# Most adaLN modulation matmuls moved out of the attention phase into layer 0's PEER query phase, with their weights streamed into a reused SBUF region

A Trainium2 kernel in raw Bass, reviewed for correctness before it was run.

## The reference

~~~python
import jax, jax.numpy as jnp
from jax import lax
import numpy as np
D_MODEL = 1024
BATCH = 1
SEQ = 128
DEPTH = 2
DEC_BATCH = 1
DEC_SEQ = 512
PAST_LEN = 128
GRID_W = 64
N_MIXERS = 2
N_ATTN_LAYERS = (DEPTH + N_MIXERS - 1) // N_MIXERS
N_POOL_LAYERS = DEPTH // N_MIXERS
N_HEADS = 8
N_KV_HEADS = 2
HEAD_DIM = 128
GROUP = N_HEADS // N_KV_HEADS
QKV_DIM = (N_HEADS + 2 * N_KV_HEADS) * HEAD_DIM
ROPE_AXIS_DIM = HEAD_DIM // 2
ROPE_THETA = 10000.0
Q_BLOCK = 128
POOL_WINDOWS = (2, 4, 8, 16)
N_POOL_GROUPS = 4
POOL_GROUP_DIM = D_MODEL // N_POOL_GROUPS
PEER_HEADS = 8
PEER_N_KEYS = 128
PEER_N_EXPERTS = PEER_N_KEYS * PEER_N_KEYS
PEER_TOPK = 16
PEER_QUERY_DIM = 256
PEER_HALF = PEER_QUERY_DIM // 2
PEER_BLOCK = 128
EPS = 1e-6
kernel_name = "hybrid_dit_gqa_pool_peer_step"
def rmsnorm(x, g):
    xf = x.astype(jnp.float32)
    y = xf * lax.rsqrt(jnp.mean(xf * xf, axis=-1, keepdims=True) + EPS)
    return y.astype(x.dtype) * g
def adaln(cond, w, b):
    m = jax.nn.silu(cond) @ w + b
    return jnp.split(m, 6, axis=-1)
def modulate(x, g, shift, scale):
    return rmsnorm(x, g) * (1.0 + scale) + shift
def grid_rope_tables(n):
    rows = n // GRID_W
    row = jnp.repeat(jnp.arange(rows), GRID_W).astype(jnp.float32)
    col = jnp.tile(jnp.arange(GRID_W), rows).astype(jnp.float32)
    half = ROPE_AXIS_DIM // 2
    inv = jnp.power(ROPE_THETA, -jnp.arange(half, dtype=jnp.float32) / half)
    ar = row[:, None] * inv[None, :]
    ac = col[:, None] * inv[None, :]
    return (jnp.cos(ar), jnp.sin(ar), jnp.cos(ac), jnp.sin(ac))
def rotate(x, cos, sin):
    half = x.shape[-1] // 2
    cos = cos[:, None, :].astype(x.dtype)
    sin = sin[:, None, :].astype(x.dtype)
    x1, x2 = x[..., :half], x[..., half:]
    return jnp.concatenate([x1 * cos - x2 * sin, x1 * sin + x2 * cos], axis=-1)
def apply_rope2d(x, tables):
    cr, sr, cc, sc = tables
    return jnp.concatenate([rotate(x[..., :ROPE_AXIS_DIM], cr, sr),
                            rotate(x[..., ROPE_AXIS_DIM:], cc, sc)], axis=-1)
def qkv_proj(h, w_qkv, q_g, k_g):
    b, s, _ = h.shape
    qkv = h @ w_qkv
    nq = N_HEADS * HEAD_DIM
    nk = N_KV_HEADS * HEAD_DIM
    q = qkv[..., :nq].reshape(b, s, N_HEADS, HEAD_DIM)
    k = qkv[..., nq:nq + nk].reshape(b, s, N_KV_HEADS, HEAD_DIM)
    v = qkv[..., nq + nk:].reshape(b, s, N_KV_HEADS, HEAD_DIM)
    return rmsnorm(q, q_g), rmsnorm(k, k_g), v
def block_attention(q, k, v):
    b, s = q.shape[:2]
    nb = s // Q_BLOCK
    qb = q.reshape(b, nb, Q_BLOCK, N_KV_HEADS, GROUP, HEAD_DIM).transpose(1, 0, 2, 3, 4, 5)
    scale = HEAD_DIM ** -0.5
    def one(qi):
        sc = jnp.einsum('bqkgd,btkd->bkgqt', qi, k).astype(jnp.float32) * scale
        p = jax.nn.softmax(sc, axis=-1).astype(v.dtype)
        return jnp.einsum('bkgqt,btkd->bqkgd', p, v)
    o = lax.map(one, qb)
    return o.transpose(1, 0, 2, 3, 4, 5).reshape(b, s, N_HEADS * HEAD_DIM)
def pool_mixer(h, w, scale):
    b, s, _ = h.shape
    hf = h.astype(jnp.float32)
    t = jnp.arange(s)
    outs = []
    for j, win in enumerate(POOL_WINDOWS):
        xg = hf[..., j * POOL_GROUP_DIM:(j + 1) * POOL_GROUP_DIM]
        cs = jnp.concatenate([jnp.zeros((b, 1, POOL_GROUP_DIM), jnp.float32), jnp.cumsum(xg, axis=1)], axis=1)
        lo = jnp.clip(t - win // 2, 0, s)
        hi = jnp.clip(t + win // 2, 0, s)
        mean = (cs[:, hi] - cs[:, lo]) / (hi - lo).astype(jnp.float32)[None, :, None]
        outs.append((mean - xg).astype(h.dtype) @ w[j])
    return jnp.concatenate(outs, axis=-1) * scale
def peer(h, wq, keys, u, v):
    b, s, d = h.shape
    x = h.reshape(-1, d)
    t = x.shape[0]
    q = (x @ wq).reshape(t, PEER_HEADS, 2, PEER_HALF)
    sc = jnp.einsum('thpc,hpnc->thpn', q, keys).astype(jnp.float32)
    s_top, i_top = lax.top_k(sc, PEER_TOPK)
    cand = (s_top[:, :, 0, :, None] + s_top[:, :, 1, None, :]).reshape(t, PEER_HEADS, PEER_TOPK * PEER_TOPK)
    cs, ci = lax.top_k(cand, PEER_TOPK)
    i1 = jnp.take_along_axis(i_top[:, :, 0], ci // PEER_TOPK, axis=-1)
    i2 = jnp.take_along_axis(i_top[:, :, 1], ci % PEER_TOPK, axis=-1)
    idx = i1 * PEER_N_KEYS + i2
    g = jax.nn.softmax(cs, axis=-1).astype(h.dtype)
    nb = t // PEER_BLOCK
    xb = x.reshape(nb, PEER_BLOCK, d)
    ib = idx.reshape(nb, PEER_BLOCK, PEER_HEADS, PEER_TOPK)
    gb = g.reshape(nb, PEER_BLOCK, PEER_HEADS, PEER_TOPK)
    def one(args):
        xi, ii, gi = args
        a = jnp.einsum('thkd,td->thk', u[ii], xi)
        act = jax.nn.gelu(a, approximate=False) * gi
        return jnp.einsum('thk,thkd->td', act, v[ii])
    out = lax.map(one, (xb, ib, gb))
    return out.reshape(b, s, d)
def setup_inputs(seed: int = 0) -> dict:
    key = jax.random.key(seed)
    ks = jax.random.split(key, 24)
    f32 = jnp.float32
    nrm = lambda k, shp: jax.random.normal(k, shp, f32)
    return {
        "x_prompt": nrm(ks[0], (BATCH, SEQ, D_MODEL)),
        "x_sample": nrm(ks[1], (DEC_BATCH, DEC_SEQ, D_MODEL)),
        "cache_k": nrm(ks[2], (DEC_BATCH, N_ATTN_LAYERS, PAST_LEN, N_KV_HEADS, HEAD_DIM)),
        "cache_v": nrm(ks[3], (DEC_BATCH, N_ATTN_LAYERS, PAST_LEN, N_KV_HEADS, HEAD_DIM)),
        "c": nrm(ks[4], (DEC_BATCH, D_MODEL)),
        "c_ctx": nrm(ks[5], (D_MODEL,)),
        "ada_w": nrm(ks[6], (DEPTH, D_MODEL, 6 * D_MODEL)) * (0.5 * D_MODEL ** -0.5),
        "ada_b": nrm(ks[7], (DEPTH, 6 * D_MODEL)) * 0.02,
        "norm_mix_g": 1.0 + 0.1 * nrm(ks[8], (DEPTH, D_MODEL)),
        "norm_ffn_g": 1.0 + 0.1 * nrm(ks[9], (DEPTH, D_MODEL)),
        "final_norm_g": 1.0 + 0.1 * nrm(ks[10], (D_MODEL,)),
        "attn_w_qkv": nrm(ks[11], (N_ATTN_LAYERS, D_MODEL, QKV_DIM)) * D_MODEL ** -0.5,
        "attn_q_norm_g": 1.0 + 0.1 * nrm(ks[12], (N_ATTN_LAYERS, HEAD_DIM)),
        "attn_k_norm_g": 1.0 + 0.1 * nrm(ks[13], (N_ATTN_LAYERS, HEAD_DIM)),
        "attn_w_o": nrm(ks[14], (N_ATTN_LAYERS, N_HEADS * HEAD_DIM, D_MODEL)) * (N_HEADS * HEAD_DIM) ** -0.5,
        "pool_w": nrm(ks[15], (N_POOL_LAYERS, N_POOL_GROUPS, POOL_GROUP_DIM, POOL_GROUP_DIM)) * POOL_GROUP_DIM ** -0.5,
        "pool_scale": 1.0 + 0.1 * nrm(ks[16], (N_POOL_LAYERS, D_MODEL)),
        "peer_wq": nrm(ks[17], (DEPTH, D_MODEL, PEER_HEADS * PEER_QUERY_DIM)) * D_MODEL ** -0.5,
        "peer_keys": nrm(ks[18], (DEPTH, PEER_HEADS, 2, PEER_N_KEYS, PEER_HALF)) * PEER_HALF ** -0.5,
        "peer_u": nrm(ks[19], (DEPTH, PEER_N_EXPERTS, D_MODEL)) * D_MODEL ** -0.5,
        "peer_v": nrm(ks[20], (DEPTH, PEER_N_EXPERTS, D_MODEL)),
    }
def reference(x_prompt, x_sample, cache_k, cache_v, c, c_ctx, ada_w, ada_b, norm_mix_g, norm_ffn_g,
              final_norm_g, attn_w_qkv, attn_q_norm_g, attn_k_norm_g, attn_w_o, pool_w, pool_scale,
              peer_wq, peer_keys, peer_u, peer_v):
    x = x_prompt
    new_k_list = []
    new_v_list = []
    for i in range(DEPTH):
        sh1, sc1, g1, sh2, sc2, g2 = adaln(c_ctx, ada_w[i], ada_b[i])
        h = modulate(x, norm_mix_g[i], sh1, sc1)
        j = i // N_MIXERS
        if i % N_MIXERS == 0:
            q, k, v = qkv_proj(h, attn_w_qkv[j], attn_q_norm_g[j], attn_k_norm_g[j])
            new_k_list.append(k)
            new_v_list.append(v)
            mix = block_attention(q, k, v) @ attn_w_o[j]
        else:
            mix = pool_mixer(h, pool_w[j], pool_scale[j])
        x = x + g1 * mix
        h = modulate(x, norm_ffn_g[i], sh2, sc2)
        x = x + g2 * peer(h, peer_wq[i], peer_keys[i], peer_u[i], peer_v[i])
    y_prompt = rmsnorm(x, final_norm_g)
    new_k = jnp.stack(new_k_list, axis=1)
    new_v = jnp.stack(new_v_list, axis=1)
    x = x_sample
    tables = grid_rope_tables(x_sample.shape[1])
    for i in range(DEPTH):
        sh1, sc1, g1, sh2, sc2, g2 = [m[:, None, :] for m in adaln(c, ada_w[i], ada_b[i])]
        h = modulate(x, norm_mix_g[i], sh1, sc1)
        j = i // N_MIXERS
        if i % N_MIXERS == 0:
            q, k, v = qkv_proj(h, attn_w_qkv[j], attn_q_norm_g[j], attn_k_norm_g[j])
            q = apply_rope2d(q, tables)
            k = apply_rope2d(k, tables)
            k_all = jnp.concatenate([cache_k[:, j], k], axis=1)
            v_all = jnp.concatenate([cache_v[:, j], v], axis=1)
            mix = block_attention(q, k_all, v_all) @ attn_w_o[j]
        else:
            mix = pool_mixer(h, pool_w[j], pool_scale[j])
        x = x + g1 * mix
        h = modulate(x, norm_ffn_g[i], sh2, sc2)
        x = x + g2 * peer(h, peer_wq[i], peer_keys[i], peer_u[i], peer_v[i])
    y_sample = rmsnorm(x, final_norm_g)
    return (y_prompt, y_sample, new_k, new_v)
_drawn_inputs = setup_inputs
def setup_inputs(seed=0):
    import zlib
    import numpy as np
    out = dict(_drawn_inputs(seed))
    spreads = {}
    factors = {'attn_q_norm_g': 2.679}
    for name, (base, spread) in spreads.items():
        noise = np.random.default_rng([zlib.crc32(name.encode()), seed]).standard_normal(out[name].shape)
        drawn = base * np.exp(spread * noise) if base else spread * noise
        out[name] = __import__('jax').numpy.asarray(drawn.astype(out[name].dtype))
    for name, factor in factors.items():
        out[name] = (out[name] * factor).astype(out[name].dtype)
    return out
~~~

## The kernel before

This version passed the check below.

Parts that the change does not touch are left out, as marked.

~~~python
from contextlib import ExitStack
import numpy as np
import concourse.bass as bass
from concourse import mybir
ALU = mybir.AluOpType
ACT = mybir.ActivationFunctionType
AX = mybir.AxisListType
F32 = mybir.dt.float32
U32 = mybir.dt.uint32
P = 128
D = 1024
K = D // P
DEPTH = 2
TS, TP = 512, 128
T = TS + TP
TILES = T // P
SEGS = ((0, TS), (TS, T))
NH, NKV, HD = 8, 2, 128
KT = (P + TS) // P
SCALE = HD ** -0.5
EPS = 1e-6
WINDOWS = (2, 4, 8, 16)
PH, NKEY, TOPK = 8, 128, 16
HP = 2 * PH
NE = NKEY * NKEY
CH = 512
NADA = 6 * D // CH
NMIX = 2 * D // CH
PAD = 8
PW = PAD + TS + 2 * PAD + TP + PAD
PSEG = ((PAD, PAD + TS), (3 * PAD + TS, 3 * PAD + T))
LOWEST = -3.0e38
RING = 4
ROWS = 8
ITERS = P // ROWS
GROUP = 4
GROUPS = NKEY // GROUP
ST = TS // P
TB = 64
HOT = 4
SLOTS = 4
TILE_ORDER = (TILES - 1,) + tuple(range(ST))
F32R = mybir.dt.float32r
O_C = 0
O_B = O_C + 2 * K
O_G = O_B + DEPTH * 6 * K
O_H = O_G + 5 * K
O_PS = O_H + 2
N_SMALL = O_PS + K
C_ID, C_ONE, C_ROT, C_IO = 0, P, 2 * P, 3 * P
N_CONST = 4 * P
ADA_FIRST = [(0, j) for j in range(NMIX)]
ADA_LATER = [(0, j) for j in range(NMIX, NADA)] + [(1, j) for j in range(NADA)]
def order_of_units():
    def ada(some, i):
        return ([(("ada",) + some[i], "A")] if i < len(some) else []) + ([(("adat",) + some[i - 1], "A")] if i else [])
    o = []
    for i in range(NMIX + 1):
        o += ada(ADA_FIRST, i)
    o += [(("norm", 0), "A")]
    for s in range(NH + NKV + 2):
        if s < NH + NKV:
            o.append((("proj", s), "A"))
        if 1 <= s < NH + NKV + 1:
            o.append((("hsum", s - 1), "A"))
        if s >= 2:
            o.append((("rot", s - 2), "D"))
    o += [(("v", t), "A") for t in range(TILES)]
    n_att = NH * TILES
    for n in range(n_att + 3):
        if n < n_att:
            o.append((("score", n), "A"))
        if n // 2 < len(ADA_LATER):
            o.append((("adat" if n % 2 else "ada",) + ADA_LATER[n // 2], "A"))
        if 2 <= n < n_att + 2:
            o.append((("pt", n - 2), "D"))
        if n >= 3 and (n - 3) % TILES == TILES - 1:
            o.append((("pv", (n - 3) // TILES), "A"))
    o += [(("wo", m), "D") for m in range(K)]
    for L in range(DEPTH):
        if L:
            o += [(("norm", 2), "A")]
            o += [(("pool", m), "D") for m in range(K)]
        o += [(("norm", 2 * L + 1), "A")]
        o += [(("wq", L, c), "A") for c in range(HP)]
        o += [(("htok", L), "A"), (("ob", L), "D")]
    o += [(("norm", 4), "A")]
    return o
def build(nc, ins, outs):
    xT_d, small_d, const_d, trig_d, inv_d, ck_d, cv_d, ada_d, qkv_d, wo_d, pw_d, wq_d, keys_d, u_d, v_d, uT_d = ins
    y_d, nk_d, nv_d = outs
    ORDER = order_of_units()
    A, Dn = {}, {}
    for name, cls in ORDER:
        table = A if cls == "A" else Dn
        table[name] = len(table)
    chunks = [(("ada",) + a, ("ada",) + a) for a in ADA_FIRST]
    chunks += [(("qkv", 0), ("proj", 3)), (("qkv", 1), ("proj", 7)), (("qkv", 2), ("v", TILES - 1))]
    chunks += [(("ada",) + a, ("ada",) + a) for a in ADA_LATER]
    chunks += [(("wo", 0), ("wo", 3)), (("wo", 1), ("wo", 7))]
    chunks += [(("wq", 0, i), ("wq", 0, 4 * i + 3)) for i in range(4)]
    chunks += [(("pool",), ("pool", K - 1))]
    chunks += [(("wq", 1, i), ("wq", 1, 4 * i + 3)) for i in range(4)]
    CN = {c[0]: n for n, c in enumerate(chunks)}
    with ExitStack() as ctx:
        def sb(name, shape, dt=F32, where=None):
            return (where or ctx).enter_context(nc.sbuf_tensor(name, shape, dt))
        def sem(name):
            return ctx.enter_context(nc.semaphore(name))
        bankA = [ctx.enter_context(nc.psum_tensor(f"bankA{i}", [P, 1024], F32)) for i in range(2)]
        bankD = [ctx.enter_context(nc.psum_tensor(f"bankD{i}", [P, 1024], F32)) for i in range(2)]
        gates_d = nc.dram_tensor("gates_scratch", [TS // TB, P, NKEY, TB], F32).ap()
        xT = sb("xT", [P, K, T])
        hT = sb("hT", [P, K, T])
        small = sb("small", [P, N_SMALL])
        const = sb("const", [P, N_CONST])
        epsb = sb("epsb", [P, 1])
        cs = sb("cs", [P, K, 2])
        mod = sb("mod", [P, DEPTH, 6, K, 2])
        amod = sb("amod", [P, DEPTH, 2, K, 2])
        idx = sb("idx", [P, P], U32)
        gate = sb("gate", [P, P])
# ... lines 123 to 130 left out
        with ExitStack() as front:
            std = sb("std", [P, T], where=front)
            keys = sb("keys", [P, HP, NKEY], where=front)
            adar = sb("adar", [2, 2, CH], where=front)
            with ExitStack() as att:
                trig = sb("trig", [P, 2, TS], where=att)
                kA = sb("kA", [P, NKV, KT * P], where=att)
                kP = sb("kP", [P, NKV, P], where=att)
                vA = sb("vA", [P, KT, NKV * HD], where=att)
                vP = sb("vP", [P, NKV * HD], where=att)
                PTp = sb("PTp", [P, 2, P], where=att)
                prob = sb("prob", [P, 2, KT * P], where=att)
                qraw = sb("qraw", [P, 2, T], where=att)
                hsq = sb("hsq", [P, 2, T], where=att)
                hstd = sb("hstd", [P, 2, T], where=att)
                qn = sb("qn", [P, 2, TS], where=att)
                ropes = sb("ropes", [P, 2, TS], where=att)
                smx = sb("smx", [P, 2, 4], where=att)
                with ExitStack() as wide:
                    qT = sb("qT", [P, HP, T], where=wide)
                    wch = sb("wch", [P, 2, K * CH], where=wide)
                    sq = sb("sq", [P, K, T], where=wide)
                with ExitStack() as gb:
                    pickT = sb("pickT", [P, 3, P], where=gb)
                    hot = sb("hot", [P, SLOTS, 2, HOT, P], where=gb)
                    gbuf = sb("gbuf", [P, 2, NKEY, TB], where=gb)
            QT, OT = qT[:, 0:NH, :], qT[:, NH:2 * NH, :]
            PT = sq[:, :, :].rearrange("p k t -> p (k t)").rearrange("p (b j q) -> p b j q", b=2, j=KT)
            with ExitStack() as rt:
                sc = sb("sc", [P, 2, TILES, NKEY], where=rt)
                sc2 = sb("sc2", [P, 2, TILES, NKEY], where=rt)
                cand = sb("cand", [P, TILES, TOPK * TOPK], where=rt)
                cand2 = sb("cand2", [P, TILES, TOPK * TOPK], where=rt)
                mask = sb("mask", [P, 2, TILES, TOPK, TOPK], where=rt)
                top = sb("top", [P, 2, TILES, TOPK], where=rt)
                topi = sb("topi", [P, 2, TILES, TOPK], U32, where=rt)
                topf = sb("topf", [P, 2, TILES, TOPK], where=rt)
                csv = sb("csv", [P, TILES, TOPK], where=rt)
                csi = sb("csi", [P, TILES, TOPK], U32, where=rt)
                pick = sb("pick", [P, 2, TILES * TOPK], U32, where=rt)
                pickf = sb("pickf", [P, 2, TILES * TOPK], where=rt)
                i12 = sb("i12", [P, TILES, 2, PH * TOPK], where=rt)
                gt = sb("gt", [P, TILES, PH * TOPK], where=rt)
                gsum = sb("gsum", [P, TILES * PH], where=rt)
            with ExitStack() as pl:
                inv = sb("inv", [P, 4, T], where=pl)
                pad = sb("pad", [P, 3, 2, PW], where=pl)
        with ExitStack() as dn:
            hh = sb("hh", [P, K, TS], F32R, where=dn)
            hl = sb("hl", [P, K, TS], F32R, where=dn)
            uraw = sb("uraw", [P, 2, D], where=dn)
            uh = sb("uh", [P, 2, D], F32R, where=dn)
            ul = sb("ul", [P, 2, D], F32R, where=dn)
            vraw = sb("vraw", [P, 2, D], where=dn)
            vh = sb("vh", [P, GROUP, D], F32R, where=dn)
            vl = sb("vl", [P, GROUP, D], F32R, where=dn)
            wt = sb("wt", [P, 2, TS], where=dn)
            wh = sb("wh", [P, GROUP, TS], F32R, where=dn)
            wl = sb("wl", [P, GROUP, TS], F32R, where=dn)
            gp = sb("gp", [P, 2, TS // TB, 2, TB], where=dn)
            rows = sb("rows", [P, RING, D], where=dn)
            htok = sb("htok", [P, D], where=dn)
            acc = sb("acc", [P, 2, D], where=dn)
        abank = [bankA[i][:, 0:TS] for i in range(2)]
        obank = [bankD[i // 2][:, 512 * (i % 2):512 * (i % 2) + TS] for i in range(4)]
        small_ready = sem("small_ready")
        in_ready = sem("in_ready")
        att_in = sem("att_in")
        keys_ready = sem("keys_ready")
        inv_ready = sem("inv_ready")
        chunk_ready = [sem(f"chunk_ready{i}") for i in range(2)]
        row_ready = [sem(f"row_ready{i}") for i in range(RING)]
        a_full = sem("a_full")
        a_free = sem("a_free")
        d_full = sem("d_full")
        d_free = sem("d_free")
        cond_ready = sem("cond_ready")
        x_ready = sem("x_ready")
        sq_ready = sem("sq_ready")
        scaled = sem("scaled")
        h_ready = sem("h_ready")
        hsq_ready = sem("hsq_ready")
        qn_ready = sem("qn_ready")
        rope_done = sem("rope_done")
        negmax_ready = sem("negmax_ready")
        prob_ready = sem("prob_ready")
        pooled_ready = sem("pooled_ready")
        sc_full = sem("sc_full")
        sc_copied = sem("sc_copied")
        mask_ready = sem("mask_ready")
        mask_scaled = sem("mask_scaled")
        mask_done = sem("mask_done")
        sc_used = sem("sc_used")
        gexp_in = sem("gexp_in")
        gexp_out = sem("gexp_out")
        routed = sem("routed")
        pickT_full = sem("pickT_full")
        pickT_ready = sem("pickT_ready")
        hot_ready = sem("hot_ready")
        hotg_ready = sem("hotg_ready")
# ... lines 231 to 264 left out
        def _(sp):
            def source(name):
                if name[0] == "ada":
                    return ada_d[name[1], name[2]]
                if name[0] == "qkv":
                    return qkv_d[name[1]]
                if name[0] == "wo":
                    return wo_d[name[1]]
                if name[0] == "wq":
                    return wq_d[name[1], name[2]]
                return pw_d
# ... lines 276 to 280 left out
            def expert_loads(L):
                def load_u(q, e, slot):
                    sp.wait_ge(ul_ready, q + 1)
                    sp.dma_start(uraw[:, slot, :], uT_d[L, bass.ds(e, 1)].rearrange("o p n -> (o p) n")).then_inc(uraw_ready[slot], 16)
                def group(g, last=False):
                    for c in range(GROUP):
                        e = g * GROUP + c
                        q = e + L * NKEY
                        sp.wait_ge(vl_ready, q + 1)
                        sp.dma_start(vraw[:, c % 2, :], v_d[L, bass.ds(e * P, P), :] if not last
                                     else v_d[L, e * P:(e + 1) * P, :]).then_inc(vraw_ready[c % 2], 16)
                        if c % 2 == 0:
                            s2 = c // 2
                            sp.wait_ge(wm_ready, q + 2)
                            src = gates_d[:, :, bass.ds(e, 2), :] if not last else gates_d[:, :, e:e + 2, :]
                            sp.dma_start(gp[:, s2, :, :, :].rearrange("p b i t -> p b (i t)"),
                                         src.rearrange("b p i t -> p b (i t)")).then_inc(gp_ready[s2], 16)
                        if not (last and c >= 2):
                            load_u(q + 2, e + 2, c % 2)
                sp.wait_ge(dense_begun, L + 1)
                load_u(L * NKEY, 0, 0)
                load_u(L * NKEY + 1, 1, 1)
                with sp.Fori(0, GROUPS - 1) as g:
                    group(g)
                group(GROUPS - 1, last=True)
            for i in range(2):
                sp.sem_inc(stored[i], 16)
            sp.dma_start(small[:, :], small_d).then_inc(small_ready, 16)
            for n, (name, last) in enumerate(chunks):
                if n >= 2 and name not in (("pool",), ("wq", 1, 0)):
                    u = chunks[n - 2][1]
                    if u in A:
                        sp.wait_ge(a_full, A[u] + 1)
                    else:
                        sp.wait_ge(d_full, Dn[u] + 1)
                src = source(name)
                sp.dma_start(wch[:, n % 2, 0:src.shape[1]], src).then_inc(chunk_ready[n % 2], 16)
                if n == 0:
                    sp.dma_start(const[:, :], const_d).then_inc(in_ready, 16)
                    sp.dma_start(xT[:, :, :], xT_d).then_inc(in_ready, 16)
                    sp.dma_start(trig[:, :, :], trig_d).then_inc(att_in, 16)
                    sp.dma_start(kA[:, :, 0:P], ck_d).then_inc(att_in, 16)
                    sp.dma_start(vA[:, 0, :], cv_d).then_inc(att_in, 16)
                    sp.dma_start(keys[:, :, :], keys_d[0]).then_inc(keys_ready, 16)
                if name == ("wo", 1):
                    sp.wait_ge(rope_done, NH + NKV)
                    sp.dma_start(nk_d, kP[:, :, :]).then_inc(out_done, 16)
                    sp.wait_ge(a_free, A[("v", TILES - 1)] + 1)
                    sp.dma_start(nv_d, vP[:, :]).then_inc(out_done, 16)
                if name == ("wq", 0, 3) or name == ("wq", 1, 3):
                    L = name[1]
                    store_gates(L)
                    expert_loads(L)
                    if L == 0:
                        sp.wait_ge(d_full, Dn[("ob", 0)] + 1)
                        sp.dma_start(keys[:, :, :], keys_d[1]).then_inc(keys_ready, 16)
                        sp.dma_start(inv[:, :, :], inv_d).then_inc(inv_ready, 16)
            for k in range(K):
                sp.wait_ge(y_ready, k + 1)
                sp.dma_start(y_d[:, k, :], hT[:, k, :]).then_inc(out_done, 16)
            sp.wait_ge(out_done, (2 + K) * 16)
        @block.gpsimd
        def _(pool):
            pool.sem_inc(hotg_ready, 1)
            for L in range(DEPTH):
                with pool.Fori(0, PH) as h:
                    pool.wait_ge(mask_ready, h + (L * PH + 1))
                    pool.sem_inc(pool_passed, 1)
                    for c in range(2):
                        last = pool.tensor_tensor(
                            mask[:, c, :, :, :], mask[:, c, :, :, :],
                            topf[:, c, :, :].unsqueeze(2).to_broadcast([P, TILES, TOPK, TOPK]), ALU.mult)
                    last.then_inc(mask_scaled, 1)
                    pool.wait_ge(mask_scaled, h + (L * PH + 1))
                    pool.sem_inc(pool_passed, 1)
# ... lines 356 to 390 left out
        def _(act):
# ... lines 392 to 394 left out
            def scores(L, c):
                n = L * HP + c
                if n >= 2:
                    act.wait_ge(sc_used, n // 2)
# ... lines 399 to 415 left out
            def experts(L):
# ... lines 417 to 421 left out
                def group(g, last=False):
                    for c in range(GROUP):
# ... lines 424 to 433 left out
                        act.copy(wh[:, c, :], wt[:, c % 2, :]).then_inc(wh_ready, 1)
                        if not (last and c >= 2):
                            split_u(q + 2, c % 2)
                split_u(L * NKEY, 0)
# ... lines 438 to 447 left out
            for name, cls in ORDER:
# ... lines 449 to 452 left out
                kind = name[0]
                if kind == "norm":
                    i = name[1]
                    if i == 0:
                        act.wait_ge(in_ready, 32)
                        act.wait_ge(step, 1)
                    for k in range(K):
                        if i in (1, 3):
                            act.wait_ge(d_free, Dn[("wo", k) if i == 1 else ("pool", k | 1)] + 1)
                        elif i:
                            act.wait_ge(x_ready, (i // 2 - 1) * K + k + 1)
                        act.activation(sq[:, k, :], xT[:, k, :], ACT.Square).then_inc(sq_ready, 1)
                    act.wait_ge(a_full, n + 1)
                    act.activation(std[:, :], bank[:, 0:T], ACT.Sqrt, bias=epsb[:, 0:1],
                                   scale=1.0 / D).then_inc(a_free, 1)
# ... lines 468 to 475 left out
                    continue
                if kind in ("proj", "hsum") and name[1] >= 2:
                    act.wait_ge(qn_ready, name[1] - 1)
                if kind == "score":
# ... lines 480 to 482 left out
                if kind == "htok":
                    scores(name[1], HP - 1)
                    route_copies(name[1])
                    act.wait_ge(dense_begun, name[1] + 1)
                act.wait_ge(a_full, n + 1)
                if kind == "ada":
                    act.copy(adar[:, name[2] % 2, :], bank[0:2, 0:CH]).then_inc(a_free, 1)
                elif kind == "adat":
                    L, j = name[1:]
                    act.copy(mod[:, L, j // 2, 4 * (j % 2):4 * (j % 2) + 4, :],
# ... lines 493 to 508 left out
                elif kind == "pv":
                    act.copy(OT[:, name[1], :], bank[:, 0:T]).then_inc(a_free, 1)
                elif kind == "wq":
                    act.copy(qT[:, name[2], :], bank[:, 0:T]).then_inc(a_free, 1)
                    if name[2]:
# ... lines 514 to 518 left out
        def _(v):
            steps = [0]
            def then(ins):
                steps[0] += 1
                ins.then_inc(step, 1)
                v.wait_ge(step, steps[0])
            def modulation(L, j0, j1, norms):
                bias = small[:, O_B + L * 6 * K:O_B + (L + 1) * 6 * K].rearrange("p (j k) -> p j k", j=6)
                v.wait_ge(a_free, A[("adat", L, j1 * D // CH - 1)] + 1)
                then(v.tensor_tensor(mod[:, L, j0:j1, :, :], mod[:, L, j0:j1, :, :],
                                     bias[:, j0:j1].unsqueeze(3).to_broadcast([P, j1 - j0, K, 2]), ALU.add))
# ... lines 530 to 534 left out
                if L == 1:
                    then(v.tensor_tensor(mod[:, L, 2, :, :], mod[:, L, 2, :, :],
                                         small[:, O_PS:O_PS + K].unsqueeze(2).to_broadcast([P, K, 2]), ALU.mult))
            def norm(i):
                L, n = divmod(i, 2)
                v.wait_ge(a_free, A[("norm", i)] + 1)
                then(v.reciprocal(std[:, :], std[:, :]))
                for k in range(K):
# ... lines 543 to 556 left out
            def attention():
# ... lines 558 to 584 left out
                def row_max(n):
                    w = KT * P if n % TILES < TILES - 1 else P
                    u = A[("score", n)]
                    if n >= 2:
                        v.wait_ge(prob_ready, n - 1)
                    v.wait_ge(a_full, u + 1)
                    then(v.tensor_reduce(smx[:, n % 2, 0:1], bankA[u % 2][:, 0:w], AX.X, ALU.max))
                    v.tensor_scalar(smx[:, n % 2, 1:2], smx[:, n % 2, 0:1], -SCALE, None, ALU.mult
                                    ).then_inc(negmax_ready, 1)
                def normalise(n):
                    w = KT * P if n % TILES < TILES - 1 else P
                    v.wait_ge(a_free, A[("score", n)] + 1)
                    then(v.reciprocal(smx[:, n % 2, 3:4], smx[:, n % 2, 2:3]))
                    v.tensor_scalar(prob[:, n % 2, 0:w], prob[:, n % 2, 0:w], smx[:, n % 2, 3:4], None, ALU.mult
                                    ).then_inc(prob_ready, 1)
                def keep_transposed(n):
                    h, t = divmod(n, TILES)
                    u = Dn[("pt", n)]
                    if t == 0 and h >= 2:
                        v.wait_ge(a_full, A[("pv", h - 2)] + 1)
                    v.wait_ge(d_full, u + 1)
                    if t < TILES - 1:
                        v.tensor_copy(PT[:, h % 2, :, t * P:(t + 1) * P],
                                      bankD[u % 2][:, 0:KT * P].rearrange("p (j q) -> p j q", q=P)).then_inc(d_free, 1)
                    else:
                        v.tensor_copy(PTp[:, h % 2, :], bankD[u % 2][:, 0:P]).then_inc(d_free, 1)
                for n in range(NH * TILES + 2):
                    if n < NH * TILES:
                        row_max(n)
                    if 1 <= n <= NH * TILES:
                        normalise(n - 1)
                    if n >= 2:
                        keep_transposed(n - 2)
                modulation(0, 2, 6, (1,))
                for m in range(K):
                    update(("wo", m), m, (0, 2))
            def pooling():
                v.wait_ge(inv_ready, 16)
                v.wait_ge(h_ready, 3 * K)
                then(v.memset(pad[:, :, :, :], 0.0))
                for j, win in enumerate(WINDOWS):
                    h2 = hT[:, 2 * j:2 * j + 2, :]
                    for c, (a, b) in enumerate(SEGS):
                        last = v.tensor_copy(pad[:, 0, :, PSEG[c][0]:PSEG[c][1]], h2[:, :, a:b])
                    then(last)
                    s, w, src = 1, PW, 0
                    while s < win:
                        w -= s
                        dst = 1 if src != 1 else 2
                        then(v.tensor_tensor(pad[:, dst, :, 0:w], pad[:, src, :, 0:w], pad[:, src, :, s:s + w], ALU.add))
                        s, src = 2 * s, dst
                    for c, (a, b) in enumerate(SEGS):
                        p0 = PSEG[c][0] - win // 2
                        last = v.tensor_tensor(sq[:, 2 * j:2 * j + 2, a:b], pad[:, src, :, p0:p0 + b - a],
                                               inv[:, j, a:b].unsqueeze(1).to_broadcast([P, 2, b - a]), ALU.mult)
                    then(last)
                    v.tensor_tensor(sq[:, 2 * j:2 * j + 2, :], sq[:, 2 * j:2 * j + 2, :], h2, ALU.subtract
                                    ).then_inc(pooled_ready, 1)
                for m in range(K):
                    update(("pool", m), m, (1, 2))
            def routing(L):
# ... lines 646 to 657 left out
                def head(h, first=False):
# ... lines 659 to 664 left out
                    sets = [(c, t) for c in range(2) for t in range(TILES)]
                    v.wait_ge(sc_copied, h * 2 + (L * HP + 2))
                    v.sem_inc(dve_passed, 1)
                    for c, t in sets:
# ... lines 669 to 734 left out
                v.tensor_copy(gate[:, :], gt[:, TILES - 1, :])
                i1, i2 = i12[:, TILES - 1, 0, :], i12[:, TILES - 1, 1, :]
                then(v.tensor_scalar(i1, i1, float(L * NKEY), None, ALU.add))
                v.scalar_tensor_tensor(out=idx[:, :], in0=i1, scalar=float(NKEY), in1=i2,
                                       op0=ALU.mult, op1=ALU.add).then_inc(idx_ready, 1)
                with v.Fori(1, TILES) as i:
# ... lines 741 to 760 left out
            def experts(L):
# ... lines 762 to 777 left out
                def group(g, row, last=False):
                    for c in range(GROUP):
# ... lines 780 to 788 left out
                        v.tensor_tensor(wl[:, c, :], wt[:, c % 2, :], wh[:, c, :].bitcast(F32), ALU.subtract
                                        ).then_inc(wl_ready, 1)
                        if not (last and c >= 2):
                            split_u(q + 2, c % 2)
                    for m in range(K):
# ... lines 794 to 820 left out
                def v_group(g, last=False):
                    it = g - ITERS + (L * 2 + 1) * ITERS
                    v.wait_ge(rows_free, it * ROWS + RING)
                    i0 = (g - ITERS) * ROWS
                    v.tensor_copy(a8[:, :], actg[:, i0:i0 + ROWS] if last else actg[:, bass.ds(i0, ROWS)]
                                  ).then_inc(step, 1)
                    v.wait_ge(step, g - ITERS + (steps[0] + 1))
# ... lines 828 to 836 left out
                n = Dn[("ob", L)]
                v.wait_ge(d_full, n + 1)
                for m in range(K):
                    last = v.scalar_tensor_tensor(out=xT[:, m, TS:T], in0=bankD[n % 2][:, m * P:(m + 1) * P],
                                                  scalar=mod[:, L, 5, m, 1:2], in1=xT[:, m, TS:T],
                                                  op0=ALU.mult, op1=ALU.add)
                    if m == K - 1:
                        last.then_inc(d_free, 1)
                    v.scalar_tensor_tensor(out=xT[:, m, 0:TS], in0=hT[:, m, 0:TS], scalar=mod[:, L, 5, m, 0:1],
                                           in1=xT[:, m, 0:TS], op0=ALU.mult, op1=ALU.add).then_inc(x_ready, 1)
                v.wait_ge(x_ready, (L + 1) * K)
            then(v.memset(epsb[:, :], EPS))
            v.sem_inc(rows_free, RING)
            v.sem_inc(ul_ready, 2)
            v.sem_inc(vl_ready, 2)
            v.sem_inc(wl_ready, 2)
            v.sem_inc(wm_ready, 4)
            v.sem_inc(acc_done, K)
            v.wait_ge(small_ready, 16)
            v.wait_ge(in_ready, 32)
            modulation(0, 0, 2, (0,))
            norm(0)
            attention()
            modulation(1, 0, 6, (0, 1))
            norm(1)
            routing(0)
            experts(0)
            norm(2)
            pooling()
            norm(3)
            routing(1)
            experts(1)
            norm(4)
        @block.tensor
        def _(pe):
            def chunk(name, cols=CH):
                n = CN[name]
                pe.wait_ge(chunk_ready[n % 2], 16 * (n // 2 + 1))
                return wch[:, n % 2, :].rearrange("p (k n) -> p k n", n=cols)
            def scores(L, c):
                if c == 0:
                    pe.wait_ge(d_free, Dn[("wo", K - 1) if L == 0 else ("pool", K - 1)] + 1)
                    pe.wait_ge(keys_ready, 16 * (L + 1))
                n = L * HP + c
                if n >= 2:
                    pe.wait_ge(sc_copied, n - 1)
                pe.wait_ge(a_free, A[("wq", L, c)] + 1)
                for t in range(TILES):
                    last = pe.matmul(bankD[c % 2][:, t * P:(t + 1) * P], qT[:, c, t * P:(t + 1) * P], keys[:, c, :],
                                     start=True, stop=True)
                last.then_inc(sc_full, 1)
            def gates(L):
                pe.wait_ge(routed, L + 1)
                pe.wait_ge(sc_copied, HP * (L + 1))
                for i in range(1, TILES):
                    t = TILE_ORDER[i]
# ... lines 893 to 908 left out
            def experts(L):
                def group(g):
                    for c in range(GROUP):
# ... lines 912 to 920 left out
                        last.then_inc(a_done, 1)
                    def out(m, chunks):
                        for c in chunks:
                            hi, lo = vh[:, c, m * P:(m + 1) * P], vl[:, c, m * P:(m + 1) * P]
                            pe.matmul(obank[m % 4], hi, wh[:, c, :], start=c == 0, stop=False)
# ... lines 926 to 946 left out
                pe.wait_ge(split_h, L + 1)
                with pe.Fori(0, GROUPS) as g:
                    group(g)
                pe.wait_ge(acc_done, (L + 1) * GROUPS * K + K)
            pe.sem_inc(g_full, SLOTS)
            pe.sem_inc(a_done, 2)
            pe.sem_inc(out_full, 1)
            for name, cls in ORDER:
                kind = name[0]
                n = (A if cls == "A" else Dn)[name]
                bank = (bankA if cls == "A" else bankD)[n % 2]
                full = a_full if cls == "A" else d_full
                if kind == "htok":
                    scores(name[1], HP - 1)
                    gates(name[1])
                if kind == "ob":
                    experts(name[1])
                if n >= 2:
                    pe.wait_ge(a_free if cls == "A" else d_free, n - 1)
                if kind == "ada":
                    L, j = name[1:]
                    if j == 0 and L == 0:
                        pe.wait_ge(cond_ready, 1)
                    w = chunk(name)
                    for k in range(K):
                        last = pe.matmul(bank[0:2, 0:CH], cs[:, k, :], w[:, k, :], start=k == 0, stop=k == K - 1)
                elif kind == "adat":
                    pe.wait_ge(a_free, A[("ada",) + name[1:]] + 1)
                    pe.wait_ge(in_ready, 32)
                    for m in range(CH // P):
                        last = pe.transpose(bank[:, 2 * m:2 * m + 2], adar[:, name[2] % 2, m * P:(m + 1) * P],
                                            ident[0:2, 0:2])
                elif kind == "norm":
                    pe.wait_ge(in_ready, 32)
                    for k in range(K):
                        pe.wait_ge(sq_ready, name[1] * K + k + 1)
                        for a, b in SEGS:
                            last = pe.matmul(bank[:, a:b], ones, sq[:, k, a:b], start=k == 0, stop=k == K - 1)
                elif kind in ("proj", "wq"):
                    c = name[-1]
                    w = chunk(("qkv", c // 4) if kind == "proj" else ("wq", name[1], c // 4))
                    for k in range(K):
                        if c == 0:
                            pe.wait_ge(h_ready, (0 if kind == "proj" else 1 + 2 * name[1]) * K + k + 1)
                        for a, b in SEGS:
                            last = pe.matmul(bank[:, a:b], w[:, k, (c % 4) * P:(c % 4 + 1) * P], hT[:, k, a:b],
                                             start=k == 0, stop=k == K - 1)
# ... lines 994 to 1000 left out
                elif kind == "v":
                    t = name[1]
                    w = chunk(("qkv", 2))
                    for k in range(K):
                        last = pe.matmul(bank[:, 0:NKV * HD], hT[:, k, t * P:(t + 1) * P], w[:, k, NKV * HD:CH],
                                         start=k == 0, stop=k == K - 1)
                elif kind == "score":
# ... lines 1008 to 1031 left out
                elif kind == "wo":
                    m = name[1]
                    pe.wait_ge(a_free, A[("pv", NH - 1)] + 1)
                    w = chunk(("wo", m // 4))
                    for h in range(NH):
                        for a, b in SEGS:
# ... lines 1038 to 1046 left out
                elif kind == "pool":
                    m = name[1]
                    pe.wait_ge(pooled_ready, m // 2 + 1)
                    w = chunk(("pool",), 256)
                    for k in range(2):
                        for a, b in SEGS:
                            last = pe.matmul(bank[:, a:b], w[:, 2 * (m // 2) + k, (m % 2) * P:(m % 2 + 1) * P],
                                             sq[:, 2 * (m // 2) + k, a:b], start=k == 0, stop=k == 1)
                last.then_inc(full, 1)
                if kind == "wq" and name[2]:
                    scores(name[1], name[2] - 1)
def shape_constants():
# ... lines 1059 to 1081 left out
def kernel(x_prompt, x_sample, cache_k, cache_v, c, c_ctx, ada_w, ada_b, norm_mix_g, norm_ffn_g,
# ... lines 1083 to 1099 left out
    cv = np.ascontiguousarray(arr["cache_v"][0, 0]).reshape(P, NKV * HD)
    ada = np.stack([rows(w, CH) for w in arr["ada_w"]])
    qkv = rows(arr["attn_w_qkv"][0], CH)
    wo = rows(arr["attn_w_o"][0], CH)
    pw = np.ascontiguousarray(arr["pool_w"][0].reshape(4, 2, P, 256).transpose(2, 0, 1, 3)).reshape(P, 2048)
    wq = np.stack([rows(w, CH) for w in arr["peer_wq"]])
    keys = np.ascontiguousarray(arr["peer_keys"].reshape(DEPTH, HP, NKEY, P).transpose(0, 3, 1, 2))
    uT = np.ascontiguousarray(arr["peer_u"].reshape(DEPTH, NKEY, P, K, P).transpose(0, 1, 4, 3, 2)
                              ).reshape(DEPTH, NKEY, P, D)
    ins = dict(xT=xT, small=small, const=const, trig=trig, inv=inv, ck=ck, cv=cv, ada=ada, qkv=qkv, wo=wo, pw=pw,
               wq=wq, keys=keys, u=arr["peer_u"], v=arr["peer_v"], uT=uT)
    outs = dict(yT=(P, K, T), nk=(P, NKV, P), nv=(P, NKV * HD))
    nc = _bacc.Bacc("TRN2", target_bir_lowering=False, num_devices=1)
    in_aps = [nc.dram_tensor("in_" + n, a.shape, F32, kind="ExternalInput").ap() for n, a in ins.items()]
    out_aps = [nc.dram_tensor("out_" + n, s, F32, kind="ExternalOutput").ap() for n, s in outs.items()]
# ... lines 1115 to 1121 left out
~~~

## The change

Only the modulation columns needed up to the first FFN norm (`ADA_MID`, six chunks) stay interleaved with attention. The remaining fourteen chunks (`ADA_LATER`) are computed between the `wq` units of layer 0, where the tensor engine otherwise waits on routing. Their weights no longer take turns in the `wch` ring. They go through `adaw`, a view of `sq` that is idle after norm 1, guarded by a new semaphore `adaw_ready`, and the vector engine applies the later modulations after `routing(0)`.

~~~diff
--- before.py
+++ after.py
@@ -49,9 +49,10 @@
 N_SMALL = O_PS + K
 C_ID, C_ONE, C_ROT, C_IO = 0, P, 2 * P, 3 * P
 N_CONST = 4 * P
 ADA_FIRST = [(0, j) for j in range(NMIX)]
-ADA_LATER = [(0, j) for j in range(NMIX, NADA)] + [(1, j) for j in range(NADA)]
+ADA_MID = [(0, j) for j in range(NMIX, 5 * D // CH)]
+ADA_LATER = [(0, j) for j in range(5 * D // CH, NADA)] + [(1, j) for j in range(NADA)]
 def order_of_units():
     def ada(some, i):
         return ([(("ada",) + some[i], "A")] if i < len(some) else []) + ([(("adat",) + some[i - 1], "A")] if i else [])
     o = []
@@ -69,10 +70,10 @@
     n_att = NH * TILES
     for n in range(n_att + 3):
         if n < n_att:
             o.append((("score", n), "A"))
-        if n // 2 < len(ADA_LATER):
-            o.append((("adat" if n % 2 else "ada",) + ADA_LATER[n // 2], "A"))
+        if n % 6 < 2 and n // 6 < len(ADA_MID):
+            o.append((("adat" if n % 6 else "ada",) + ADA_MID[n // 6], "A"))
         if 2 <= n < n_att + 2:
             o.append((("pt", n - 2), "D"))
         if n >= 3 and (n - 3) % TILES == TILES - 1:
             o.append((("pv", (n - 3) // TILES), "A"))
@@ -81,9 +82,12 @@
         if L:
             o += [(("norm", 2), "A")]
             o += [(("pool", m), "D") for m in range(K)]
         o += [(("norm", 2 * L + 1), "A")]
-        o += [(("wq", L, c), "A") for c in range(HP)]
+        for c in range(HP):
+            o.append((("wq", L, c), "A"))
+            if L == 0 and c:
+                o += ada(ADA_LATER, c - 1)
         o += [(("htok", L), "A"), (("ob", L), "D")]
     o += [(("norm", 4), "A")]
     return o
 def build(nc, ins, outs):
@@ -95,9 +99,9 @@
         table = A if cls == "A" else Dn
         table[name] = len(table)
     chunks = [(("ada",) + a, ("ada",) + a) for a in ADA_FIRST]
     chunks += [(("qkv", 0), ("proj", 3)), (("qkv", 1), ("proj", 7)), (("qkv", 2), ("v", TILES - 1))]
-    chunks += [(("ada",) + a, ("ada",) + a) for a in ADA_LATER]
+    chunks += [(("ada",) + a, ("ada",) + a) for a in ADA_MID]
     chunks += [(("wo", 0), ("wo", 3)), (("wo", 1), ("wo", 7))]
     chunks += [(("wq", 0, i), ("wq", 0, 4 * i + 3)) for i in range(4)]
     chunks += [(("pool",), ("pool", K - 1))]
     chunks += [(("wq", 1, i), ("wq", 1, 4 * i + 3)) for i in range(4)]
@@ -154,8 +158,9 @@
                     pickT = sb("pickT", [P, 3, P], where=gb)
                     hot = sb("hot", [P, SLOTS, 2, HOT, P], where=gb)
                     gbuf = sb("gbuf", [P, 2, NKEY, TB], where=gb)
             QT, OT = qT[:, 0:NH, :], qT[:, NH:2 * NH, :]
+            adaw = sq[:, :, :].rearrange("p k t -> p (k t)")[:, 0:K * CH]
             PT = sq[:, :, :].rearrange("p k t -> p (k t)").rearrange("p (b j q) -> p b j q", b=2, j=KT)
             with ExitStack() as rt:
                 sc = sb("sc", [P, 2, TILES, NKEY], where=rt)
                 sc2 = sb("sc2", [P, 2, TILES, NKEY], where=rt)
@@ -203,8 +208,9 @@
         a_full = sem("a_full")
         a_free = sem("a_free")
         d_full = sem("d_full")
         d_free = sem("d_free")
+        adaw_ready = sem("adaw_ready")
         cond_ready = sem("cond_ready")
         x_ready = sem("x_ready")
         sq_ready = sem("sq_ready")
         scaled = sem("scaled")
@@ -302,8 +308,13 @@
                 load_u(L * NKEY + 1, 1, 1)
                 with sp.Fori(0, GROUPS - 1) as g:
                     group(g)
                 group(GROUPS - 1, last=True)
+            def load_later(i0, i1):
+                for i in range(i0, i1):
+                    sp.wait_ge(a_full, A[("ada",) + ADA_LATER[i - 1] if i else ("norm", 1)] + 1)
+                    L, j = ADA_LATER[i]
+                    sp.dma_start(adaw, ada_d[L, j]).then_inc(adaw_ready, 16)
             for i in range(2):
                 sp.sem_inc(stored[i], 16)
             sp.dma_start(small[:, :], small_d).then_inc(small_ready, 16)
             for n, (name, last) in enumerate(chunks):
@@ -312,8 +323,12 @@
                     if u in A:
                         sp.wait_ge(a_full, A[u] + 1)
                     else:
                         sp.wait_ge(d_full, Dn[u] + 1)
+                if name == ("wq", 0, 2):
+                    load_later(0, 4)
+                if name == ("wq", 0, 3):
+                    load_later(4, 8)
                 src = source(name)
                 sp.dma_start(wch[:, n % 2, 0:src.shape[1]], src).then_inc(chunk_ready[n % 2], 16)
                 if n == 0:
                     sp.dma_start(const[:, :], const_d).then_inc(in_ready, 16)
@@ -328,8 +343,10 @@
                     sp.wait_ge(a_free, A[("v", TILES - 1)] + 1)
                     sp.dma_start(nv_d, vP[:, :]).then_inc(out_done, 16)
                 if name == ("wq", 0, 3) or name == ("wq", 1, 3):
                     L = name[1]
+                    if L == 0:
+                        load_later(8, len(ADA_LATER))
                     store_gates(L)
                     expert_loads(L)
                     if L == 0:
                         sp.wait_ge(d_full, Dn[("ob", 0)] + 1)
@@ -614,9 +631,9 @@
                     if 1 <= n <= NH * TILES:
                         normalise(n - 1)
                     if n >= 2:
                         keep_transposed(n - 2)
-                modulation(0, 2, 6, (1,))
+                modulation(0, 2, 5, (1,))
                 for m in range(K):
                     update(("wo", m), m, (0, 2))
             def pooling():
                 v.wait_ge(inv_ready, 16)
@@ -856,11 +873,12 @@
             v.wait_ge(in_ready, 32)
             modulation(0, 0, 2, (0,))
             norm(0)
             attention()
-            modulation(1, 0, 6, (0, 1))
             norm(1)
             routing(0)
+            modulation(0, 5, 6, ())
+            modulation(1, 0, 6, (0, 1))
             experts(0)
             norm(2)
             pooling()
             norm(3)
@@ -966,9 +984,13 @@
                 if kind == "ada":
                     L, j = name[1:]
                     if j == 0 and L == 0:
                         pe.wait_ge(cond_ready, 1)
-                    w = chunk(name)
+                    if (L, j) in ADA_LATER:
+                        pe.wait_ge(adaw_ready, 16 * (ADA_LATER.index((L, j)) + 1))
+                        w = adaw.rearrange("p (k n) -> p k n", n=CH)
+                    else:
+                        w = chunk(name)
                     for k in range(K):
                         last = pe.matmul(bank[0:2, 0:CH], cs[:, k, :], w[:, k, :], start=k == 0, stop=k == K - 1)
                 elif kind == "adat":
                     pe.wait_ge(a_free, A[("ada",) + name[1:]] + 1)
~~~

## The check

The check is the build for the chip, then a run in the instruction-level simulator with its race detector on. The run must end, and the outputs must be finite and agree with the reference within bounds. The ways it can end:

A. it passes
B. a data race: two accesses to the same memory (SBUF, PSUM or DRAM) that nothing orders, a PSUM bank conflict among them
C. a semaphore race: a wait that different increments can meet, or an increment or clear that is not ordered with a wait and can change what the wait sees
D. deadlock or hang: instructions wait on each other for ever, whether the build finds the cycle, the simulator stops, or the run times out
E. NaN or inf turns up in an output or on the way
F. wrong values: finite, but they differ from the reference by more than the check allows
G. a read of memory that was never written or still holds another tile's data, or an access out of bounds
H. the build refuses the kernel: no space, an operand or instruction that the hardware rules do not allow, or a check of the builder such as low-precision accumulation
I. the chip stops the program with an error

## The review, before the run

**Unit lists.** `NADA` is 12 and `NMIX` is 4, so `ADA_MID` is (0,4)..(0,9) and `ADA_LATER` has 14 entries. In attention, `n % 6 < 2` places six ada/adat pairs at n = 0,1 up to 30,31, all below 43. In the `wq` loop, `ada(ADA_LATER, c - 1)` gives ada 0 at c=1, ada 13 at c=14 and the last adat at c=15. Nothing is lost or doubled.

**Modulation consumers.** `modulation(0, 2, 5, (1,))` waits for adat (0,9), which exists, and covers the gate of the mixer and the shift and scale of norm 1. Column 5 is first used at the end of `experts(0)`, after `modulation(0, 5, 6, ())`. Safe.

**`adar`.** Slots alternate by `j % 2`. Ada i+2 follows adat i on the tensor engine, and the ACT copy waits `a_full`. Safe.

**`adaw` over `sq`.** It needs 4096 of 5120 columns. The first load waits for `("norm", 1)` in `a_full`, so the reads of the squares are over. Each later load waits for the previous ada unit, so a single buffer is enough.

**Overlays.** `gbuf` spans columns 4480..20864 of the wide area and `sq` starts at 18432, so they overlap. The last ada matmul precedes `gates(0)` in tensor program order, and ACT also waits for its `a_full`. The `rt` buffers total about 10600 columns, below the 11528 where the wide area starts. The expert buffers cover `adar` and `sq`. On the vector engine `experts(0)` follows `modulation(1, 0, 6, (0, 1))`, which waits for adat (1,11). The hidden `dense_begun` code should hold back the others.

**Chunk ring.** With fewer ada chunks, `(wq,0,0)` is n=15, `(wq,0,1)` is n=16 and `(wq,0,2)` is n=17. The load uses `n % 2` with `n` from `enumerate(chunks)`, and `chunk()` uses `n % 2` and `n // 2` from `CN`, which numbers the same list, so the counts agree.

**SP order against tensor order: least trust.** For name `("wq", 0, 2)`, SP first runs the old ring wait. `u = chunks[n - 2][1]` is `("wq", 0, 3)`, the last user of chunk `(wq,0,0)`, and `sp.wait_ge(a_full, A[u] + 1)` follows. The exemption covers only `("pool",)` and `("wq", 1, 0)`. Only after that wait comes `load_later(0, 4)`, the first call that can issue a DMA into `adaw`.

The tensor engine walks `ORDER`: wq 0, wq 1, ada (0,10), wq 2, ada (0,11), adat (0,10), wq 3. At ada (0,10) it runs `pe.wait_ge(adaw_ready, 16 * (ADA_LATER.index((L, j)) + 1))`, which is 16.

The A indices follow from the list:
- First ada pairs take 0..7 and norm 0 is 8.
- Twenty proj/hsum units end at 28 and five v units end at 33.
- Attention's 40 + 12 + 8 units end at 93, so norm 1 is 94.
- wq 0 is 95, wq 1 is 96, ada (0,10) is 97, wq 2 is 98, ada (0,11) is 99, adat (0,10) is 100, wq 3 is 101.

SP therefore waits for `a_full >= 102`. The tensor engine stops before unit 97 completes, so `a_full` stays at 97. `adaw_ready` stays at 0, because its only source is the DMA in `load_later`, queued behind SP's wait. No other engine increments either semaphore.

ACT then waits for `a_full >= 98`. The vector engine's first routing head waits for `sc_copied >= 2`, while the tensor engine has issued only score 0. Nothing can break the cycle. This is the unsatisfiable set of waits that the Trainium skill's "Debugging Trainium Hangs" page names as a cause of hangs.

The next site repeats the pattern. `("wq", 0, 3)` waits for wq 7, which needs ada 4 and ada 5, whose loads are in `load_later(4, 8)` after that same wait. Calling `load_later` before the ring wait would match the tensor order. For instance, loads 0..3 need only ada 0..2, which need chunk `(wq,0,0)` alone.

**Before that point.** Every changed wait through attention, `wo` and norm 1 can be met, and no new unordered access was found there. One more semaphore and no new SBUF allocation give the build nothing to refuse.

Chances: A 2%, B 2%, C 1%, D 92%, E 0.5%, F 1%, G 0.5%, H 1%, I 0%.

Forecast: D

## The result

The version deadlocked.

~~~text
DeadlockException: Deadlock detected!
simulate(): machine quiescent with 43 timeline(s) still parked — deadlock:
  core 0 I-1365: parked on SemWait { wait: SyncWait { sync_type: semaphore, id: 111, ant_name: Some("a_full"), wait_mode: sem_ge_imm, wait_value: Some(98), wait_reg: None }, receive_overhead_ns: 8 }
  core 0 I-1367: parked on DeviceAcquire { device: Engine { engine: Activation, component: WAIT_STAGE }, role: OTHER, parts: DeviceParts { mask: 65535, mode: 0 } }
  core 0 I-1369: parked on DeviceAcquire { device: Engine { engine: Activation, component: WAIT_STAGE }, role: OTHER, parts: DeviceParts { mask: 65535, mode: 0 } }
  core 0 I-1371: parked on DeviceAcquire { device: Engine { engine: Activation, component: WAIT_STAGE }, role: OTHER, parts: DeviceParts { mask: 65535, mode: 0 } }
  core 0 I-1373: parked on DeviceAcquire { device: Engine { engine: Activation, component: WAIT_STAGE }, role: OTHER, parts: DeviceParts { mask: 65535, mode: 0 } }
  core 0 I-1375: parked on DeviceAcquire { device: Engine { engine: Activation, component: WAIT_STAGE }, role: OTHER, parts: DeviceParts { mask: 65535, mode: 0 } }
  core 0 I-1377: parked on DeviceAcquire { device: Engine { engine: Activation, component: WAIT_STAGE }, role: OTHER, parts: DeviceParts { mask: 65535, mode: 0 } }
  core 0 I-3388: parked on SemWait { wait: SyncWait { sync_type: semaphore, id: 128, ant_name: Some("sc_copied"), wait_mode: sem_ge_imm, wait_value: Some(2), wait_reg: None }, receive_overhead_ns: 11 }
  core 0 I-446: parked on SemWait { wait: SyncWait { sync_type: semaphore, id: 129, ant_name: Some("mask_ready"), wait_mode: sem_ge_reg, wait_value: None, wait_reg: Some("Pool_tmp_443") }, receive_overhead_ns: 8 }
  core 0 I-6308: parked on DeviceAcquire { device: Engine { engine: PE, component: WAIT_STAGE }, role: OTHER, parts: DeviceParts { mask: 65535, mode: 0 } }
  core 0 I-6308: parked on SemWait { wait: SyncWait { sync_type: semaphore, id: 115, ant_name: Some("adaw_ready"), wait_mode: sem_ge_imm, wait_value: Some(16), wait_reg: None }, receive_overhead_ns: 29 }
  core 0 I-6309: parked on DeviceAcquire { device: Engine { engine: PE, component: WAIT_STAGE }, role: OTHER, parts: DeviceParts { mask: 65535, mode: 0 } }
  core 0 I-6310: parked on DeviceAcquire { device: Engine { engine: PE, component: WAIT_STAGE }, role: OTHER, parts: DeviceParts { mask: 65535, mode: 0 } }
  core 0 I-6311: parked on DeviceAcquire { device: Engine { engine: PE, component: WAIT_STAGE }, role: OTHER, parts: DeviceParts { mask: 65535, mode: 0 } }
[cut]
~~~

## The repair

A later version passed the same check. Against the failing version:

~~~diff
--- before.py
+++ after.py
@@ -312,28 +312,28 @@
             def load_later(i0, i1):
                 for i in range(i0, i1):
                     sp.wait_ge(a_full, A[("ada",) + ADA_LATER[i - 1] if i else ("norm", 1)] + 1)
                     L, j = ADA_LATER[i]
                     sp.dma_start(adaw, ada_d[L, j]).then_inc(adaw_ready, 16)
             for i in range(2):
                 sp.sem_inc(stored[i], 16)
             sp.dma_start(small[:, :], small_d).then_inc(small_ready, 16)
             for n, (name, last) in enumerate(chunks):
+                if name == ("wq", 0, 2):
+                    load_later(0, 4)
+                if name == ("wq", 0, 3):
+                    load_later(4, 8)
                 if n >= 2 and name not in (("pool",), ("wq", 1, 0)):
                     u = chunks[n - 2][1]
                     if u in A:
                         sp.wait_ge(a_full, A[u] + 1)
                     else:
                         sp.wait_ge(d_full, Dn[u] + 1)
-                if name == ("wq", 0, 2):
-                    load_later(0, 4)
-                if name == ("wq", 0, 3):
-                    load_later(4, 8)
                 src = source(name)
                 sp.dma_start(wch[:, n % 2, 0:src.shape[1]], src).then_inc(chunk_ready[n % 2], 16)
                 if n == 0:
                     sp.dma_start(const[:, :], const_d).then_inc(in_ready, 16)
                     sp.dma_start(xT[:, :, :], xT_d).then_inc(in_ready, 16)
                     sp.dma_start(trig[:, :, :], trig_d).then_inc(att_in, 16)
                     sp.dma_start(kA[:, :, 0:P], ck_d).then_inc(att_in, 16)
                     sp.dma_start(vA[:, 0, :], cv_d).then_inc(att_in, 16)
                     sp.dma_start(keys[:, :, :], keys_d[0]).then_inc(keys_ready, 16)
~~~

## Which parts matter

Each of these was run through the same check:

- only the part of the repair at lines 321 to 321 (from `if n >= 2 and name not in (("pool",), ("wq", 1, 0)):`) of the failing version: failed with a data race ("RaceCondition: Single-core race (core 0) / WRITE(sq) without proper synchronization with prior op WRITE(sq) that updates adaw_ready to 64, but this WRITE only waited on adaw_ready >= 48. Both are SDMA packets (numbered per (queue, engine) ring, over the whole run, in the order their producers registered them): prior is packets on HWDGE queue of SP (qSPDynamicHW) engines 0,1,2,3,4,5,6,7,8,9,10,11,12,13,14,15 (#29 on engine 0); current is packets on HWDGE queue of SP (qSPDynamicHW) engines 0,1,2,3,4,5,6,7,8,9,10,11,12,13,14,15 (#30 on engine 0): same ring ")
- only the part of the repair at lines 327 to 330 (from `if name == ("wq", 0, 2):`) of the failing version: deadlocked, as before

## Why

**The fault.** For the chunk `("wq", 0, 2)` the sync engine runs two things in this order:

- the old ring wait, `sp.wait_ge(a_full, A[u] + 1)`;
- then `load_later(0, 4)`, the first call that fills `adaw`.

The wait protects the `wch` slot that the chunk will overwrite. The chunk is n = 17, so `u = chunks[n - 2][1]` is the last user of chunk 15, `("wq", 0, 3)`.

The change placed units that need `adaw` in front of that user in the tensor engine's order. `ORDER` gives wq 1 = 96, ada (0,10) = 97, wq 2 = 98, ada (0,11) = 99, adat (0,10) = 100 and wq 3 = 101.

**The cycle, in code order.**

- The tensor engine finishes wq 1 and score 0. At ada (0,10) it stops on `pe.wait_ge(adaw_ready, 16 * (ADA_LATER.index((L, j)) + 1))`, which is 16.
- The sync engine stands at `a_full >= 102` for wq 3. It holds the only increment of `adaw_ready`, which lies after that wait.
- The tensor engine holds the only increments of `a_full`, and it stops at 97. Neither side can move.

**The message.** The tool shows the tensor engine parked on `adaw_ready` with wait value 16. An Activation instruction is parked on `a_full` with wait value 98, which is unit 97 plus one.

The wait for 2 on `sc_copied` is the vector engine's first routing head. Score 1 comes only after wq 2. GpSimd's wait on `mask_ready` follows from the stalled routing. These waits are consequences, not part of the cycle. The sync engine's own line is not in the printed part, because the list is cut; its value of 102 is counted from the code.

**The repair.** It moves the two calls above the ring wait, which takes an insertion and a deletion. The runs of parts show that both are needed.

- *Deletion alone* still deadlocks. Loads 0 to 7 then have no call at all, and `adaw_ready` stays at 0.
- *Insertion alone* gets past this deadlock but leaves the old calls, so loads 0 to 3 are issued again. After load 3 (`adaw_ready` to 64), the ring wait for 102 is already met, because load 3 itself waited for ada index 2 (unit 102, `a_full >= 103`). The repeated load 0 waits only for norm 1, long past, and writes `adaw` while load 3 may be in flight. The latest load known to have landed is the third, through the matmul that waited for 48. This is the tool's "updates adaw_ready to 64" against "only waited on adaw_ready >= 48".

The moved order is a cure. Loads 0 to 3 depend on ada 0 to 2, which precede or directly follow wq 3 and need only chunk `("wq", 0, 0)`. The ring wait is then already met. In the same way loads 4 to 7 wait for ada 3 to 6, and ada 6 directly follows wq 7. All of this needs only chunks `("wq", 0, 0)` and `("wq", 0, 1)`.

At `("wq", 0, 3)` the failing order holds the same trap: it waits for wq 7, behind ada 4 and 5. The run stopped before reaching it, and fixing only the first site is not run.

The body of `load_later`, the `load_later(8, len(ADA_LATER))` call, the reuse of `sq`, the unit lists and the moved modulations are unchanged by the repair and passed with it.

## On a chip

Yes, it would hang: each engine waits for an increment that lies behind the other's wait, and no timing can release them. This rests on the code's program order and on the Trainium skill's "Debugging Trainium Hangs", which lists unsatisfiable semaphore waits as a cause of kernel hangs. No chip run is shown.

## The review in hindsight

The review was right. The deciding step was to write the sync engine's sequence (ring wait, then `load_later(0, 4)`) beside the tensor engine's unit order, and to number the units: "SP therefore waits for `a_full >= 102`. The tensor engine stops before unit 97 completes". The tool's values 98 for ACT, 2 for `sc_copied` and 16 for `adaw_ready` are the ones it gave.

It also named the second site and the move that the later version made. One sentence could be fuller: "No other engine increments either semaphore" is true, but it leaves implicit that the tensor engine is the one source of `a_full`, which is half of the cycle.

## What to carry to other kernels

When a new load is added to an engine's instruction stream, which runs its waits and DMA issues in program order, list the waits already in front of it and find which consumer units must finish to meet them. If any of those units comes after a user of the new load in the consuming engine's order, the two engines block each other, even though each wait is sensible alone. Check that each wait in front of a load can be met by units that come before that load's user, and when moving a load, remove the old call: a leftover copy here turned the deadlock into a write-write race on a single buffer.
